# A change to a kernel

A Trainium2 kernel in raw Bass. Each change is traced through the code before it is run; then its result is given, and at the end why.

## The inputs

From the reference program:

~~~python
D_MODEL = 2048
BATCH = 1
SEQ = 256
DEPTH = 1
DEC_BATCH = 8
DEC_SEQ = 8
PAST_LEN = 1024
PAGE_SIZE = 128
N_HEADS = 16
HEAD_DIM = 64
KV_HEADS = 4
NSA_WIDTH = N_HEADS * HEAD_DIM
KV_WIDTH = KV_HEADS * HEAD_DIM
ROT_DIM = HEAD_DIM // 4
ROPE_THETA = 500000.0
L_CMP = 32
STRIDE = 16
CMP_R = L_CMP // STRIDE
CMP_HIDDEN = 128
L_SEL = 64
SEL_RATIO = L_SEL // STRIDE
SEL_INNER = (L_SEL - L_CMP) // STRIDE + 1
TOP_N = 16
WINDOW = 512
WIN_QB = 128
SEL_QB = 32
SGU_WIDTH = D_MODEL // 2
SGU_GROUPS = 8
SGU_GROUP_DIM = SGU_WIDTH // SGU_GROUPS
CHUNK = 128
MIX_WIDTH = NSA_WIDTH + SGU_WIDTH
IN_COLS = NSA_WIDTH + 6 * KV_WIDTH + 3 * N_HEADS + 2 * SGU_WIDTH
N_MEM = 256
MEM_HEADS = 4
MEM_HEAD_DIM = 128
MEM_WIDTH = MEM_HEADS * MEM_HEAD_DIM
N_GROUPS = 4
EXPERTS_PER_GROUP = 4
N_EXPERTS = N_GROUPS * EXPERTS_PER_GROUP
TOP_K_IN_GROUP = 2
EXPERT_FF = 512
EPS = 1e-6
NEG_INF = -1e30
BIG = 1e9
kernel_name = 'nsa_gmlp_hybrid_step'
~~~

The reference program's inputs, by name, type and shape:

~~~text
x_prompt: float32 [1, 256, 2048]
x_sample: float32 [8, 8, 2048]
cache_cmp_k: float32 [1, 80, 128, 4, 64]
cache_cmp_v: float32 [1, 80, 128, 4, 64]
cache_sel_k: float32 [1, 80, 128, 4, 64]
cache_sel_v: float32 [1, 80, 128, 4, 64]
cache_win_k: float32 [1, 8, 512, 4, 64]
cache_win_v: float32 [1, 8, 512, 4, 64]
cache_mem_k: float32 [1, 8, 256, 4, 128]
cache_mem_v: float32 [1, 8, 256, 4, 128]
page_table: int32 [8, 8]
mem_prompt: float32 [1, 256, 2048]
w_in: float32 [1, 2048, 4656]
g_attn_norm: float32 [1, 2048]
pe_cmp_k: float32 [1, 32, 64]
w_cmp_k1: float32 [1, 2048, 128]
w_cmp_k2: float32 [1, 128, 64]
pe_cmp_v: float32 [1, 32, 64]
w_cmp_v1: float32 [1, 2048, 128]
w_cmp_v2: float32 [1, 128, 64]
g_sgu_v: float32 [1, 1024]
w_sgu: float32 [1, 8, 128, 128]
b_sgu: float32 [1, 8, 128]
g_nsa_out: float32 [1, 1024]
g_sgu_out: float32 [1, 1024]
w_out: float32 [1, 2048, 2048]
g_mem_norm: float32 [1, 2048]
g_mem_src: float32 [1, 2048]
w_mem_q: float32 [1, 2048, 512]
w_mem_k: float32 [1, 2048, 512]
w_mem_v: float32 [1, 2048, 512]
w_mem_o: float32 [1, 512, 2048]
g_moe_norm: float32 [1, 2048]
w_router_group: float32 [1, 2048, 4]
w_router_expert: float32 [1, 2048, 16]
w_exp_gate: float32 [1, 16, 2048, 512]
w_exp_up: float32 [1, 16, 2048, 512]
w_exp_down: float32 [1, 16, 512, 2048]
g_final: float32 [2048]
~~~

## The kernel

This version passes the check below. Parts that the changes do not touch are left out, as marked.

~~~python
from contextlib import ExitStack, contextmanager
import concourse.bass as bass
import numpy as np
from concourse import mybir
F32 = mybir.dt.float32
I32 = mybir.dt.int32
ALU = mybir.AluOpType
ACT = mybir.ActivationFunctionType
AX = mybir.AxisListType.X
D = 2048
P = 128
KC = D // P
# ... lines 13 to 15 left out
NS = NB * NT
# ... lines 17 to 36 left out
IN_COLS = 4656
NMEM = 256
MH = 4
# ... lines 40 to 107 left out
def trunk(nc, A, out, scratch, const_at):
    top = ExitStack()
    with top:
# ... lines 111 to 122 left out
        bank = [bank2[i // 2][:, 512 * (i % 2):512 * (i % 2) + 512] for i in range(8)]
# ... lines 124 to 143 left out
            def _(sp):
                sp.dma_start(const[:, :], A["const"]).then_inc(const_loaded, 16)
                for dst, src in ((gain_attn, "g_attn_norm"), (gain_src, "g_mem_src"), (gain_mem, "g_mem_norm"),
                                 (gain_moe, "g_moe_norm")):
                    sp.dma_start(dst[:, :], A[src][0].rearrange("(p c) -> p c", c=KC)).then_inc(const_loaded, 16)
                sp.dma_start(gain_mix[0:64, :], A["g_nsa_out"][0].rearrange("(p c) -> p c", c=KC)).then_inc(const_loaded, 16)
                sp.dma_start(gain_mix[64:128, :], A["g_sgu_out"][0].rearrange("(p c) -> p c", c=KC)).then_inc(const_loaded, 16)
                sp.wait_ge(const_loaded, 16 * 7)
        def norm_transpose(tag, tiles, segs, stores=(), ahead=(), last=()):
            n, ns, width = len(tiles), len(segs), segs[0][1] - segs[0][0]
# ... lines 154 to 156 left out
            with ExitStack() as scope:
                hn = sb(scope, tag + "_hn", [P, 2, D])
                junk = hn[:, 1, 0:width]
# ... lines 160 to 162 left out
                def _(act):
                    for i, (src, _, _, loaded) in enumerate(tiles):
                        if loaded:
                            act.wait_ge(*loaded)
                        for j, (a, b) in enumerate(segs):
                            k = i * ns + j
                            if k:
                                act.wait_ge(squared, k)
                            act.activation(junk, src[:, a:b], ACT.Square,
                                           accum_out=ms[:, k:k + 1]).then_inc(squared, 1)
                    act.wait_ge(scaled, 1)
                    act.activation(ms[:, :], ms[:, :], ACT.Sqrt).then_inc(rooted, 1)
                @block.vector
                def _(dve):
                    own = dve_steps.on(dve)
                    dve.wait_ge(squared, n * ns)
                    dve.tensor_scalar(ms[:, :], ms[:, :], 1.0 / width, EPS, ALU.mult, ALU.add).then_inc(scaled, 1)
# ... lines 180 to 203 left out
                def _(pe):
                    for i in range(n):
                        pe.wait_ge(normed, ns * (i + 1))
                        if i >= 2:
                            pe.wait_ge(drained, 4 * (i - 1))
                        for c in range(KC):
                            mm = pe.transpose(bank[(i % 2) * 4 + c // 4][:, (c % 4) * P:(c % 4) * P + P],
                                              hn[:, i % 2, c:D:KC], ident)
                            if c % 4 == 3:
                                mm.then_inc(turned, 1)
                if stores or ahead or last:
                    @block.sync
                    def _(sp):
                        for dst, src, loaded in ahead:
                            sp.dma_start(dst, src).then_inc(loaded, 16)
                        for i, (dst, rows) in enumerate(stores):
                            sp.wait_ge(normed, ns * (i + 1))
                            sp.dma_start(dst, hn[0:rows, i % 2, :]).then_inc(stored[i % 2], 16)
                        for v in range(2):
                            if stores:
                                sp.wait_ge(stored[v], 16 * ((len(stores) + 1 - v) // 2))
                        for dst, src, loaded in last:
                            sp.dma_start(dst, src).then_inc(loaded, 16)
        def transpose_jobs(tag, jobs, loads=(), after=None):
            turned = [sem(tag + f"_turned{v}") for v in range(2)]
            copied = [sem(tag + f"_copied{v}") for v in range(2)]
            loaded = sem(tag + "_loaded")
            with nc.Block() as block:
                @block.sync
                def _(sp):
                    for dst, src in loads:
                        sp.dma_start(dst, src).then_inc(loaded, 16)
                @block.tensor
                def _(pe):
                    if loads:
                        pe.wait_ge(loaded, 16 * len(loads))
                    if after:
                        pe.wait_ge(*after)
                    for n, (blocks, _) in enumerate(jobs):
                        b = n % 4
                        if n >= 4:
                            pe.wait_ge(copied[n % 2], n // 2 - 1)
                        for rows, cols, off, src in blocks:
                            mm = pe.transpose(bank[b][0:cols, off:off + rows], src, ident[0:rows, 0:rows])
                        mm.then_inc(turned[n % 2], 1)
                def copies(eng, copy, v):
                    for n, (_, pairs) in enumerate(jobs):
                        if n % 2 != v:
                            continue
                        eng.wait_ge(turned[v], n // 2 + 1)
                        for dst, view in pairs:
                            ins = copy(dst, view(bank[n % 4]))
                        ins.then_inc(copied[v], 1)
                @block.scalar
                def _(act):
                    copies(act, act.copy, 0)
                @block.vector
                def _(dve):
                    copies(dve, dve.tensor_copy, 1)
        def project(tag, hT, toks, plan, wbuf, residual=False, chunks=KC, aside=None, first=None, x_loaded=None):
            loaded = [first if first and u == 0 else sem(tag + f"_w_loaded{u}") for u in range(2)]
            ready = [sem(tag + f"_ready{u}") for u in range(2)]
            copied = [sem(tag + f"_copied{u}") for u in range(2)]
            pairs, tile_of, peeled = plan
            def tiles(eng, body):
                if pairs:
                    with eng.Fori(0, pairs) as i:
                        for u in range(2):
                            body(u, i, *tile_of(i, u))
                for n, tile in enumerate(peeled):
                    body(n % 2, pairs + n // 2, *tile)
            with nc.Block() as block:
                @block.sync
                def _(sp):
                    def load(u, i, w, width, dst):
                        sp.wait_ge(ready[u], i * toks)
                        sp.dma_start(wbuf[u][:, 0:chunks, 0:width], w).then_inc(loaded[u], 16)
                    if not first:
                        tiles(sp, load)
                        return
                    if pairs:
                        w, width, _ = tile_of(0, 1)
                        sp.dma_start(wbuf[1][:, 0:chunks, 0:width], w).then_inc(loaded[1], 16)
                        with sp.Fori(1, pairs) as i:
                            for u in range(2):
                                load(u, i, *tile_of(i, u))
                    for n, tile in enumerate(peeled):
                        if pairs or n:
                            load(n % 2, pairs + n // 2, *tile)
                @block.tensor
                def _(pe):
                    def multiply(u, i, w, width, dst):
                        pe.wait_ge(loaded[u], i * 16 + 16)
# ... lines 297 to 304 stand in the diff
                def _(act):
                    if residual:
                        return
                    if aside:
                        act.wait_ge(ready[0], 1)
                        aside(act)
# ... lines 311 to 317 stand in the diff
                    if x_loaded:
                        dve.wait_ge(*x_loaded)
# ... lines 320 to 327 stand in the diff
        w_view = lambda name: A[name][0].rearrange("(p c) n -> p c n", c=KC)
        with ExitStack() as scope:
            hmT = sb(scope, "hmT", [P, KC, NMEM])
            wbuf = [sb(scope, f"w_mem{u}", [P, KC, 512]) for u in range(2)]
            mem_w_loaded = sem("mem_w_loaded")
            with ExitStack() as inner:
                mem_x = sb(inner, "mem_x", [P, 2, D])
                mem_loaded = sem("mem_loaded")
                with nc.Block() as block:
                    @block.sync
                    def _(sp):
                        sp.dma_start(mem_x[:, :, :], A["mem_prompt"][0].rearrange("(r p) n -> p r n", p=P)).then_inc(mem_loaded, 16)
                norm_transpose("mem_src", [(mem_x[:, r, :], gain_src, hmT[:, :, r * P:(r + 1) * P], (mem_loaded, 16))
                                           for r in range(2)], [(0, D)], ahead=[(wbuf[0][:, :, :], w_view("w_mem_k"), mem_w_loaded)])
            project("mem_kv", hmT, 2, (0, None, [
                (w_view("w_mem_k"), 512, lambda r: mem_kv[:, r, 0:512]),
                (w_view("w_mem_v"), 512, lambda r: mem_kv[:, r, 512:1024])]), wbuf, first=mem_w_loaded)
        attn = top.enter_context(ExitStack())
        Z = sb(attn, "Z", [P, TILES, IN_COLS])
        with ExitStack() as scope:
            hT = sb(scope, "hT", [P, KC, TILES * P])
            wbuf = [sb(scope, "w_in0", [P, KC, 512])]
            w_in = w_view("w_in")
            w_in_loaded = sem("w_in_loaded")
            with ExitStack() as inner:
                x0 = sb(inner, "x0", [P, TILES, D])
                x_loaded = sem("x_loaded")
                with nc.Block() as block:
                    @block.sync
                    def _(sp):
                        sp.dma_start(x0[0:NS, 2, :], A["x_sample"].rearrange("b t n -> (b t) n")).then_inc(x_loaded, 16)
                        for r in range(2):
                            sp.dma_start(x0[:, r, :], A["x_prompt"][0, r * P:(r + 1) * P, :]).then_inc(x_loaded, 16)
                    @block.vector
                    def _(dve):
                        dve.memset(x0[NS:P, 2, :], 0.0)
                norm_transpose("attn", [(x0[:, r, :], gain_attn, hT[:, :, r * P:(r + 1) * P], (x_loaded, 48))
                                        for r in range(TILES)], [(0, D)],
                               ahead=[(wbuf[0][:, :, :], w_in[:, :, 0:512], w_in_loaded)])
            wbuf.append(sb(scope, "w_in1", [P, KC, 512]))
            def shift_windows(act):
                for cache, dst in (("cache_win_k", "win_k_s"), ("cache_win_v", "win_v_s")):
                    act.dma_start(out[dst][0, :, 0:WIN - NT].rearrange("b (s t) g d -> b s (t g d)", s=NT),
                                  A[cache][0, :, NT:WIN].rearrange("b (s t) g d -> b s (t g d)", s=NT)).then_inc(window_out, 16)
            project("w_in", hT, TILES, (4, lambda i, u: (w_in[:, :, bass.ds(i * 1024 + u * 512, 512)], 512,
                                                       lambda r: Z[:, r, bass.ds(i * 1024 + u * 512, 512)]), [
                (w_in[:, :, 4096:4608], 512, lambda r: Z[:, r, 4096:4608]),
                (w_in[:, :, 4608:IN_COLS], 48, lambda r: Z[:, r, 4608:IN_COLS])]), wbuf, aside=shift_windows, first=w_in_loaded)
        qT = sb(attn, "qT", [P, 8, TILES * P])
        qrT = sb(attn, "qrT", [P, 8, TILES * P])
        kT = sb(attn, "kT", [P, 4, TILES * P])
        state_out = sem("state_out")
        with ExitStack() as scope:
            QQ = sb(scope, "QQ", [P, TILES, 1024])
            QR = sb(scope, "QR", [P, TILES, 1024])
            vgain = sb(scope, "vgain", [P, SW])
            with ExitStack() as inner:
                ta = sb(inner, "rope_a", [P, 256])
                tb = sb(inner, "rope_b", [P, 256])
                vjunk = sb(inner, "vjunk", [P, SW])
                vms = sb(inner, "vms", [P, TILES])
                q_copied, v_squared, v_scaled, v_rooted = (sem(x) for x in ("q_copied", "v_squared", "v_scaled", "v_rooted"))
                roped, gated, v_ready, vgain_loaded = (sem(x) for x in ("roped", "gated", "v_ready", "vgain_loaded"))
                block = inner.enter_context(nc.Block())
                @block.scalar
                def _(act):
                    own = act_steps.on(act)
                    for r in range(TILES):
                        for c in range(2):
                            a = C_Q + 512 * c
                            for dst in (QR, QQ):
                                act.copy(dst[:, r, 512 * c:512 * c + 512].rearrange("p (j g d) -> p g j d", j=NJ, g=2),
                                         Z[:, r, a:a + 512].rearrange("p (g j d) -> p g j d", j=NJ, g=2)).then_inc(q_copied, 1)
                    own.link(act.activation(Z[:, :, C_U:IN_COLS], Z[:, :, C_U:IN_COLS], ACT.Gelu_apprx_tanh))
                    for r in range(TILES):
                        if r:
                            act.wait_ge(v_squared, r)
                        act.activation(vjunk[:, :], Z[:, r, C_V:C_V + SW], ACT.Square,
                                       accum_out=vms[:, r:r + 1]).then_inc(v_squared, 1)
                    act.activation(Z[:, :, C_G:C_G + 48], Z[:, :, C_G:C_G + 48], ACT.Sigmoid).then_inc(gated, 1)
                    act.wait_ge(v_scaled, 1)
                    act.activation(vms[:, :], vms[:, :], ACT.Sqrt).then_inc(v_rooted, 1)
                @block.vector
                def _(dve):
                    own = dve_steps.on(dve)
                    cos2 = cst("cos2", to="p (r n) -> p r n", r=TILES)
                    sin2 = cst("sin2", to="p (r n) -> p r n", r=TILES)
                    def rope(x, r, n, like):
                        def over(v):
                            while len(v.shape) < len(x.shape):
                                v = v.unsqueeze(1)
                            return v.to_broadcast(list(x.shape[:-1]) + [v.shape[-1]])
                        a, b = like(ta[:, 0:n * ROT]), like(tb[:, 0:n * ROT])
                        dve.tensor_tensor(a, x, over(cos2[:, r, :]), ALU.mult)
                        ix = tuple([slice(None)] * (len(x.shape) - 1))
                        dve.tensor_tensor(b[ix + (slice(0, 8),)], x[ix + (slice(8, 16),)], over(sin2[:, r, 0:8]), ALU.mult)
                        own.link(dve.tensor_tensor(b[ix + (slice(8, 16),)], x[ix + (slice(0, 8),)], over(sin2[:, r, 8:16]), ALU.mult))
                        own.link(dve.tensor_tensor(x, a, b, ALU.add))
                    dve.wait_ge(q_copied, 4 * TILES)
                    for r in range(TILES):
                        rope(QR[:, r, :].rearrange("p (h d) -> p h d", d=HD)[:, :, 0:ROT], r, NH,
                             lambda v: v.rearrange("p (h d) -> p h d", d=ROT))
                        rope(Z[:, r, C_KS:C_KS + 1024].rearrange("p (k h d) -> p k h d", k=2, d=HD)[:, :, 0:NG, 0:ROT], r, 2 * NG,
# ... lines 431 to 433 left out
                    dve.tensor_scalar(vms[:, :], vms[:, :], 1.0 / SW, EPS, ALU.mult, ALU.add).then_inc(v_scaled, 1)
# ... lines 435 to 437 left out
                    for r in range(TILES):
                        v = Z[:, r, C_V:C_V + SW]
# ... lines 440 to 442 left out
                def _(sp):
# ... lines 444 to 448 left out
                    def state(kind, col):
                        for r in range(2):
                            store(out[kind + "_p"][0, 0, r * P:(r + 1) * P].rearrange("r g d -> r (g d)"),
                                         Z[:, r, col:col + KVW])
                    def state_s(kind, col):
                        store(out[kind + "_s"][0].rearrange("b t g d -> (b t) (g d)"),
                                     Z[0:NS, 2, col:col + KVW])
# ... lines 456 to 467 left out
                    for kind, col in (("win_k_s", C_KW), ("win_v_s", C_VW)):
                        for b in range(NB):
                            store(out[kind][0, b, WIN - NT:WIN].rearrange("t g d -> t (g d)"),
                                         Z[b * NT:(b + 1) * NT, 2, col:col + KVW])
                    sp.wait_ge(gated, 1)
                    store(scratch["gates"], Z[0:NS, 2, C_G:C_G + 48])
                    sp.wait_ge(v_ready, TILES)
                    store(out["sgu_v_s"][0].rearrange("b t n -> (b t) n"), Z[0:NS, 2, C_V:C_V + SW])
# ... lines 476 to 479 left out
            for r in range(TILES):
# ... lines 481 to 485 left out
                jobs.append(([(P, P, n * P, Z[:, r, col:col + P]) for n, col in enumerate((C_KS, C_KS + P, C_KW, C_KW + P))],
# ... lines 487 to 498 left out
        with ExitStack() as scope:
# ... lines 500 to 526 left out
            with nc.Block() as block:
# ... lines 528 to 607 left out
                def regroup(eng, copy, v, turn):
# ... lines 609 to 611 left out
                    copy(rawg[0:n, v, :].rearrange("p (g s d) -> p g s d", g=NG, d=HD),
                         raw[0:n, v, :].rearrange("p (s g d) -> p g s d", g=NG, d=HD)).then_inc(regrouped[v], 1)
                def copy_blocks(eng, copy, v, turn, u):
                    wide = 4 * (NSUBP if is_prompt(turn) else P)
                    for k in range(4):
                        q = 2 * k + v
                        eng.wait_ge(sub_turned[v][k // 2], turn * 2 + k % 2 + 1)
                        copy(subT[:, u, q, 0:wide], bank[q % 4][:, 0:wide]).then_inc(sub_copied[v], 1)
                @block.scalar
                def _(act):
                    def step(turn, u, i, left):
                        if left > 0:
                            copy_blocks(act, act.copy, 0, turn + 1, 1 - u)
                        if left > 1:
                            regroup(act, act.copy, 0, turn + 2)
                        cols = NG * NCP if is_prompt(turn) else 2 * NG * NCS
                        act.wait_ge(hid_summed, turn + 1)
                        act.wait_ge(kv_made, turn)
                        act.activation(hid[:, 0:cols], bank[4][:, 0:cols], ACT.Silu, bias=pe_bias[:, u:u + 1]).then_inc(hid_ready, 1)
                    act.wait_ge(pe_ready, 1)
                    regroup(act, act.copy, 0, 0)
                    copy_blocks(act, act.copy, 0, 0, 0)
                    regroup(act, act.copy, 0, 1)
                    turns(act, step)
# ... lines 636 to 671 left out
        with ExitStack() as scope:
# ... lines 673 to 680 left out
            with nc.Block() as block:
                @block.sync
                def _(sp):
                    for h in range(NH):
                        sp.dma_start(gates_ht[h * NT:(h + 1) * NT, :, :],
                                     scratch["gates"][:, 3 * h:3 * h + 3].rearrange("(b t) c -> t b c", b=NB)).then_inc(gates_loaded, 16)
                @block.vector
                def _(dve):
# ... lines 689 to 709 left out
                    own.link(dve.tensor_tensor(ps[:, 0], inner[:, :, :, 0], inner[:, :, :, 1], ALU.add))
                    own.link(dve.tensor_tensor(ps[:, 1], ps[:, 0], inner[:, :, :, 2], ALU.add))
# ... lines 712 to 724 left out
                def _(act):
                    act.wait_ge(cmp_centred, 1)
                    act.activation(pc[:, :, :], sc[:, :, :], ACT.Exp).then_inc(cmp_exp, 1)
                @block.tensor
                def _(pe):
                    pe.wait_ge(bd_ready, 8)
                    for b in range(NB):
                        for c in range(2):
                            mm = pe.matmul(bank[0][:, NCS * b:NCS * b + NCS], q_bd[:, c, b, :], kcT[:, c, NCS * b:NCS * b + NCS],
                                           start=(c == 0), stop=(c == 1))
                    mm.then_inc(cmp_scored, 1)
                    pe.wait_ge(cmp_prob, 1)
                    pe.matmul(bank[1][:, 0:NB * NCS], cst("group"), pc[:, :, :].rearrange("p b n -> p (b n)"),
                              start=True, stop=True).then_inc(cmp_grouped, 1)
                    pe.wait_ge(cmp_gated, 1)
                    for b in range(NB):
                        mm = pe.transpose(bank[2 + b // 4][0:NCS, (b % 4) * P:(b % 4) * P + P], sc[:, b, :], ident)
                    mm.then_inc(cmp_turned, 1)
        with ExitStack() as scope:
# ... lines 744 to 767 left out
            with nc.Block() as block:
                @block.sync
                def _(sp):
                    def load(b, u, i, left):
                        ids = [sp.value_load(pages[0:1, bass.ds(b * NPG + j, 1)], min_val=0, max_val=A["cache_sel_k"].shape[1] - 1)
                               for j in range(NPG)]
                        for kind in "kv":
                            if kind == "k":
                                sp.wait_ge(k_turned[1], b * 3)
                                to, done = k_in[:, :, :], k_loaded
                            else:
                                sp.wait_ge(o_made[u], i)
                                to, done = v_in[:, u, :, :], v_loaded[u]
                            for j in range(NPG):
                                sp.dma_start(to[:, j, :], A["cache_sel_" + kind][0, bass.ds(ids[j], 1)].rearrange("o p g d -> (o p) (g d)")).then_inc(done, 16)
                            sp.dma_start(to[:, NPG:12, :], A["cache_win_" + kind][0, bass.ds(b, 1)].rearrange("o (n p) g d -> p (o n) (g d)", p=P)).then_inc(done, 16)
                    samples(sp, load)
# ... lines 785 to 789 left out
                def _(pe):
# ... lines 791 to 816 left out
                    def step(b, u, i, left):
                        if left:
                            scores(b + 1)
                        for n, blocks in enumerate(PBLOCKS):
# ... lines 821 to 824 left out
                            for k, (slot, off, width) in enumerate(blocks):
                                mm = pe.transpose(bank[6 + n % 2][0:width, k * P:k * P + P], s[:, u, off:off + width], ident)
# ... lines 827 to 833 left out
                        for c in range(2):
                            cols = slice(c * P, c * P + P)
                            terms = [(v_in[:, u, n, cols], pT[:, n, :]) for n in range(8)] \
                                + [(Z[0:NS, 2, C_VS + c * P:C_VS + c * P + P], pT[0:NS, 8, :])] \
                                + [(v_in[:, u, 8 + n, cols], pT[:, 9 + n, :]) for n in range(4)] \
                                + [(Z[0:NS, 2, C_VW + c * P:C_VW + c * P + P], pT[0:NS, 13, :])] \
# ... lines 840 to 847 left out
                def copy_keys(eng, copy, v, b):
                    for n, (c, m) in enumerate(KBLOCKS):
                        if n % 2 == v:
                            eng.wait_ge(k_turned[v], b * 3 + n // 2 + 1)
                            copy(keyT[:, c, 512 * m:512 * m + 512], bank[4 + v]).then_inc(k_copied[v], 1)
                BRANCHES = ((0, S_W), (S_W, S_W + WIN + NS))
                @block.scalar
                def _(act):
# ... lines 856 to 860 left out
                    def values(b):
                        act.copy(vc_now[:, :], vc[:, bass.ds(b, 1), :].rearrange("p o n -> p (o n)")).then_inc(vc_ready, 1)
                    copy_keys(act, act.copy, 0, 0)
                    values(0)
                    copy_keys(act, act.copy, 0, 1)
                    exps(0, 0)
                    def step(b, u, i, left):
                        for n, blocks in enumerate(PBLOCKS):
# ... lines 869 to 871 left out
                            for k in part:
                                act.copy(pT[0:NS, blocks[k][0], :], bank[6 + n % 2][0:NS, k * P:k * P + P])
                            a, z, slot = full[0], full[-1] + 1, blocks[full[0]][0]
                            act.copy(pT[:, slot:slot + z - a, :], bank[6 + n % 2][:, a * P:z * P].rearrange("p (k r) -> p k r", r=P)).then_inc(p_copied, 1)
# ... lines 876 to 879 left out
                        if left > 1:
                            copy_keys(act, act.copy, 0, b + 2)
                    samples(act, step)
                @block.vector
                def _(dve):
# ... lines 885 to 888 left out
                    def take(b, u):
# ... lines 890 to 892 left out
                        for a, width, src, mask in (
# ... lines 894 to 897 left out
                            dst = s[:, u, a:a + width]
                            if a == 0:
                                dst = dst.rearrange("p (k l) -> p k l", l=LSEL)
                            ins = dve.scalar_tensor_tensor(out=dst, in0=src, scalar=SCALE, in1=mask, op0=ALU.mult, op1=ALU.add)
# ... lines 902 to 942 left out
        with ExitStack() as scope:
# ... lines 944 to 950 left out
            turned, copied = sem("p_turned"), sem("p_copied")
# ... lines 952 to 960 left out
            with nc.Block() as block:
                @block.tensor
                def _(pe):
                    def scores(n):
                        r, g, kind = STEPS[n]
                        c, half = g // 2, slice(64 * (g % 2), 64 * (g % 2) + 64)
# ... lines 967 to 969 left out
                        if kind == 0:
                            if n >= 2:
                                pe.wait_ge(o_taken, n - 1)
                            for j in range(NJ):
                                pe.matmul(bank[4][:, NCP * j:NCP * j + NCP], qT[half, 4 * c + j, rows], kcT_p[half, c, :],
                                          start=True, stop=True)
                        for j in range(NJ):
                            mm = pe.matmul(bank2[kind][:, SEQ * j:SEQ * j + keys], qrT[half, 4 * c + j, rows],
                                           kT[half, 2 * kind + c, 0:keys], start=True, stop=True)
                        mm.then_inc(scored, 1)
                    def finish(n):
# ... lines 981 to 984 left out
                        for m, blocks in enumerate(blocks_of(r, kind)):
                            k = BEFORE[n] + m
                            if k >= 2:
                                pe.wait_ge(copied, k - 1)
                            for y, (_, src, width) in enumerate(blocks):
                                mm = pe.transpose(bank[6 + k % 2][0:width, y * P:y * P + P], src, ident)
                            mm.then_inc(turned, 1)
                        pe.wait_ge(copied, BEFORE[n + 1])
# ... lines 993 to 995 left out
                        for j in range(NJ):
                            for kt in range(r + 1):
                                mm = pe.matmul(bank[5][:, (kind * NJ + j) * HD:(kind * NJ + j) * HD + HD], pT[:, slot(r, kind, j, kt), :],
                                               Z[:, kt, col + HD * g:col + HD * g + HD], start=(kt == 0), stop=(kt == r))
# ... lines 1000 to 1010 left out
                def _(act):
# ... lines 1012 to 1021 left out
                    for n, (r, g, kind) in enumerate(STEPS):
                        for m, blocks in enumerate(blocks_of(r, kind)):
                            act.wait_ge(turned, BEFORE[n] + m + 1)
                            w, first = blocks[0][2], blocks[0][0]
                            act.copy(pT[0:w, first:first + len(blocks), :],
                                     bank[6 + (BEFORE[n] + m) % 2][0:w, 0:len(blocks) * P].rearrange("p (k r) -> p k r", r=P)).then_inc(copied, 1)
# ... lines 1028 to 1030 left out
                def _(pool):
                    for n, (r, g, kind) in enumerate(STEPS):
                        if kind == 0:
                            c_mul = cst("cmp_mul", to="p (r k) -> p r k", r=2)[:, r, :].unsqueeze(1).to_broadcast([P, NJ, NCP])
                            pool.wait_ge(exp_c_ready, n // 2 + 1)
                            pool.tensor_tensor(s_c[:, :, :], s_c[:, :, :], c_mul, ALU.mult).then_inc(c_ready, 1)
                @block.vector
                def _(dve):
                    own = dve_steps.on(dve)
                    def take(n):
# ... lines 1041 to 1044 left out
                        if kind == 0:
                            c_add = cst("cmp_add", to="p (r k) -> p r k", r=2)[:, r, :].unsqueeze(1).to_broadcast([P, NJ, NCP])
                            dve.scalar_tensor_tensor(out=s_c[:, :, :], in0=bank[4][:, 0:NJ * NCP].rearrange("p (j k) -> p j k", j=NJ),
                                                     scalar=SCALE, in1=c_add, op0=ALU.mult, op1=ALU.add)
                        dve.scalar_tensor_tensor(out=s[:, kind, :, 0:keys], in0=bank2[kind][:, :].rearrange("p (j k) -> p j k", j=NJ)[:, :, 0:keys],
                                                 scalar=SCALE, in1=causal, op0=ALU.mult, op1=ALU.add).then_inc(s_taken, 1)
# ... lines 1051 to 1056 left out
                    def weigh(n):
# ... lines 1058 to 1066 left out
                        gate = Z[:, r, C_G + 12 * g:C_G + 12 * g + 12].rearrange("p (j c) -> p c j", c=3)
# ... lines 1068 to 1077 left out
                        if kind == 0:
                            own.link(dve.tensor_tensor(o_part[:, 0, :], o_part[:, 0, :], o_part[:, 2, :], ALU.add))
                        else:
                            own.link(dve.tensor_tensor(mix[:, r, 256 * g:256 * g + 256], o_part[:, 0, :], o_part[:, 1, :], ALU.add))
# ... lines 1082 to 1086 left out
        with ExitStack() as scope:
# ... lines 1088 to 1104 left out
            with nc.Block() as block:
                @block.gpsimd
                def _(pool):
                    pool.memset(mix[NS:P, 2, :], 0.0)
                @block.vector
                def _(dve):
# ... lines 1111 to 1118 left out
                    for r in range(TILES):
                        rows = P if r < 2 else NS
                        dve.wait_ge(mixed, r + 1)
                        for g in range(SG):
                            bias = bT[:, g:g + 1] if r < 2 else rep[:, SG * NT + g:SG * NT + g + 1]
                            b = (0, 2, 5)[r] + g // 4
                            dve.scalar_tensor_tensor(out=mix[0:rows, r, SW + P * g:SW + P * g + P], in0=bank[b][0:rows, P * (g % 4):P * (g % 4) + P],
                                                     scalar=bias, in1=Z[0:rows, r, C_U + P * g:C_U + P * g + P], op0=ALU.add, op1=ALU.mult)
                @block.tensor
                def _(pe):
# ... lines 1129 to 1133 left out
                    for r in range(TILES):
# ... lines 1135 to 1137 left out
                        for g in range(SG):
                            b = (0, 2, 5)[r] + g // 4
                            lhsT = wsT[:, g, :] if r < 2 else bd[:, g].rearrange("p b t -> p (b t)")
                            mm = pe.matmul(bank[b][0:rows, P * (g % 4):P * (g % 4) + P], lhsT,
                                           Z[0:rows, r, C_V + P * g:C_V + P * g + P], start=True, stop=True)
# ... lines 1143 to 1149 left out
        wbuf = [sb(w_out_scope, f"w_out{u}", [P, KC, 512]) for u in range(2)]
        with nc.Block() as block:
            @block.sync
            def _(sp):
                sp.dma_start(x[0:NS, 2, :], A["x_sample"].rearrange("b t n -> (b t) n")).then_inc(x_again, 16)
                sp.dma_start(x[:, 0:2, :], A["x_prompt"][0].rearrange("(r p) n -> p r n", p=P)).then_inc(x_again, 16)
                sp.dma_start(wbuf[0][:, :, :], w_view("w_out")[:, :, 0:512]).then_inc(w_out_loaded, 16)
            @block.vector
            def _(dve):
                dve.memset(x[NS:P, 2, :], 0.0)
        norm_transpose("mix", [(mix[:, r, :], gain_mix, mixT[:, :, r * P:(r + 1) * P], None) for r in range(TILES)],
                       [(0, SW), (SW, D)])
        with ExitStack() as scope:
            w_out = w_view("w_out")
            project("w_out", mixT, TILES, (2, lambda i, u: (w_out[:, :, bass.ds(i * 1024 + u * 512, 512)], 512,
                                                          lambda r: x[:, r, bass.ds(i * 1024 + u * 512, 512)]), []), wbuf, residual=True, first=w_out_loaded, x_loaded=(x_again, 32))
        w_out_scope.close()
        mix_scope.close()
        with ExitStack() as era:
            o_mT = sb(era, "o_mT", [P, MH, TILES * P])
            with ExitStack() as scope:
# ... lines 1171 to 1175 left out
                with ExitStack() as inner:
                    hT = sb(inner, "hT_mem", [P, KC, TILES * P])
                    w_q = sb(inner, "w_q", [P, KC, MW])
                    wq_loaded, hq_made = sem("wq_loaded"), sem("hq_made")
                    norm_transpose("mem", [(x[:, r, :], gain_mem, hT[:, :, r * P:(r + 1) * P], None) for r in range(TILES)], [(0, D)],
# ... lines 1181 to 1183 left out
                    with nc.Block() as block:
                        @block.tensor
                        def _(pe):
                            pe.wait_ge(wq_loaded, 16)
                            for h in range(MH):
                                for c in range(KC):
                                    mm = pe.matmul(bank[h][:, 0:TILES * P], w_q[:, c, h * MD:(h + 1) * MD], hT[:, c, :],
                                                   start=(c == 0), stop=(c == KC - 1))
                                mm.then_inc(hq_made, 1)
                        @block.vector
                        def _(dve):
                            for h in range(MH):
                                dve.wait_ge(hq_made, h + 1)
                                dve.tensor_copy(hqT[:, h, :], bank[h][:, 0:TILES * P])
# ... lines 1198 to 1211 left out
                copied = [sem(f"m_copied{v}") for v in range(2)]
# ... lines 1213 to 1217 left out
                with nc.Block() as block:
                    @block.tensor
                    def _(pe):
                        pe.wait_ge(m_v_loaded, 16 * NB)
                        for n in range(4):
# ... lines 1223 to 1234 left out
                            for m, blocks in enumerate(BLOCKS[n]):
                                k = M_BEFORE[n] + m
                                if k >= 2:
                                    pe.wait_ge(copied[k % 2], k // 2)
# ... lines 1239 to 1241 left out
                            for v in range(2):
                                pe.wait_ge(copied[v], half_up(M_BEFORE[n + 1], v))
# ... lines 1244 to 1257 left out
                    def copy_blocks(eng, copy, v, n):
                        for m, blocks in enumerate(BLOCKS[n]):
                            k = M_BEFORE[n] + m
                            if k % 2 == v:
                                eng.wait_ge(turned[v], k // 2 + 1)
                                copy(pT[:, blocks[0][0]:blocks[-1][0] + 1, :],
                                     bank[2 + v][:, 0:len(blocks) * P].rearrange("p (k r) -> p k r", r=P)).then_inc(copied[v], 1)
                    @block.scalar
                    def _(act):
                        for n in range(4):
                            act.wait_ge(max_ready, n + 1)
                            for j in range(PARTS[n]):
                                act.activation(s[:, j, :], s[:, j, :], ACT.Exp, bias=stat[:, 0, j:j + 1],
                                               accum_out=stat[:, 1, j:j + 1]).then_inc(exp_ready, 1)
                            copy_blocks(act, act.copy, 0, n)
# ... lines 1273 to 1302 left out
            with ExitStack() as scope:
                wbuf = [sb(scope, f"w_o{u}", [P, MH, 512]) for u in range(2)]
                w_o = A["w_mem_o"][0].rearrange("(c p) n -> p c n", p=P)
                project("w_mem_o", o_mT, TILES, (2, lambda i, u: (w_o[:, :, bass.ds(i * 1024 + u * 512, 512)], 512,
                                                                lambda r: x[:, r, bass.ds(i * 1024 + u * 512, 512)]), []), wbuf,
                        residual=True, chunks=MH)
# ... lines 1309 to 1323 left out
        with ExitStack() as scope:
            w_r = sb(scope, "w_r", [P, KC, 20])
            wr_loaded = sem("r_wr_loaded")
            hT = sb(scope, "hT_moe", [P, KC, TILES * P])
            norm_transpose("moe", [(x[:, r, :], gain_moe, hT[:, :, r * P:(r + 1) * P], None) for r in range(TILES)], [(0, D)],
# ... lines 1329 to 1348 left out
            with nc.Block() as block:
                @block.tensor
                def _(pe):
                    pe.wait_ge(wr_loaded, 32)
                    for r in range(TILES):
                        for c in range(KC):
                            mm = pe.matmul(bank[0][:, 20 * r:20 * r + 20], hT[:, c, r * P:(r + 1) * P], w_r[:, c, :],
                                           start=(c == 0), stop=(c == KC - 1))
                    mm.then_inc(logits_made, 1)
                    pe.wait_ge(sel_ready, 1)
                    for r in range(TILES):
                        for q in range(r):
                            pe.matmul(bank[1][:, NE * r:NE * r + NE], cst("ones"), sel[:, 2, q, :], start=(q == 0), stop=False)
                        pe.matmul(bank[1][:, NE * r:NE * r + NE], cst("tri_strict"), sel[:, 2, r, :], start=(r == 0), stop=True)
                    for q in range(TILES):
                        mm = pe.matmul(bank[1][:, 3 * NE:4 * NE], cst("ones"), sel[:, 2, q, :], start=(q == 0), stop=(q == TILES - 1))
                    mm.then_inc(rank_made, 1)
                @block.scalar
                def _(act):
                    act.wait_ge(g_centred, 1)
                    act.activation(eg[:, :, :], eg[:, :, :], ACT.Exp).then_inc(g_exp, 1)
                    act.wait_ge(e_centred, 1)
                    act.activation(m[:, 5, :], m[:, 4, :], ACT.Exp).then_inc(e_exp, 1)
                @block.vector
                def _(dve):
# ... lines 1374 to 1378 left out
                    dve.tensor_scalar(blank[:, :, 2:3].rearrange("p n o -> p (n o)").bitcast(I32),
                                      cst("token")[:, 0:1].to_broadcast([P, 49]), float(2 * TILES * P), None, ALU.add).then_inc(blank_ready, 1)
# ... lines 1381 to 1401 left out
                    L(dve.scalar_tensor_tensor(out=fl[:, 1], in0=oh[:, 1], scalar=NEG, in1=fl[:, 0], op0=ALU.mult, op1=ALU.add))
# ... lines 1403 to 1410 left out
                    L(dve.tensor_tensor(sel[:, 2], sel[:, 0], sel[:, 1], ALU.add))
                    dve.tensor_tensor(sel[:, 2], sel[:, 2], wide(cst("valid"), NE), ALU.mult).then_inc(sel_ready, 1)
                    dve.wait_ge(e_exp, 1)
                    L(dve.tensor_scalar(m[:, 6, :], m[:, 5, :], 1.0, None, ALU.add))
# ... lines 1415 to 1419 left out
                    for k in range(2):
# ... lines 1421 to 1424 left out
                        L(dve.tensor_tensor(pos[:, 1, :], pos[:, 1, :], pos[:, 0, :], ALU.add))
                        for n in range(1, TILES):
                            L(dve.tensor_scalar(pos[:, 2, :], pos[:, 0, :], n * P - 0.5, float((NE - 1) * P), ALU.is_gt, ALU.mult))
                            L(dve.tensor_tensor(pos[:, 1, :], pos[:, 1, :], pos[:, 2, :], ALU.add))
                        dve.tensor_copy(pos_i[:, k, :], pos[:, 1, :])
                        dve.tensor_copy(row[:, :, k, 0].bitcast(I32), cst("token"))
                        L(dve.tensor_scalar(row[:, :, k, 2].bitcast(I32), cst("token"), float(k * TILES * P), None, ALU.add))
# ... lines 1432 to 1436 left out
                    L(dve.tensor_tensor(cnt[:, 1:2], cnt[:, 1:2], cnt[:, 2:3], ALU.add))
                    L(dve.tensor_scalar(pairs[0:1, 0:1], cnt[0:1, 1:2], NE / 2.0, NE / 2.0, ALU.mult, ALU.add))
                @block.gpsimd
                def _(pool):
                    pool.wait_ge(blank_ready, 1)
                    pool.dma_start(scratch["slots"].rearrange("(n p) c -> p n c", p=P), blank[:, :, :]).then_inc(blanked, 16)
                    pool.wait_ge(blanked, 16)
                    pool.wait_ge(rows_ready, 1)
                    for k in range(2):
                        for r in range(TILES):
                            rows = P if r < 2 else NS
                            pool.indirect_dma_start(out=scratch["slots"], out_offset=bass.IndirectOffsetOnAxis(ap=pos_i[0:rows, k, r:r + 1], axis=0),
                                                    in_=row[0:rows, r, k, :], in_offset=None).then_inc(slotted, 16)
                    pool.wait_ge(slotted, 16 * 2 * TILES)
        with ExitStack() as scope:
            slot = sb(scope, "slot", [P, 2, 4])
            rows_in = sb(scope, "rows_in", [P, 2, D])
            hT = sb(scope, "hT_e", [P, 2, KC, P])
# ... lines 1455 to 1468 left out
            with nc.Block() as block:
                @block.sync
                def _(sp):
                    n = sp.value_load(pairs[0:1, 0:1], min_val=NE // 2, max_val=TILES * NE // 2)
                    with sp.Fori(1, n * 2) as turn:
                        for used, loads in expert_loads(turn % NE):
                            sp.wait_ge(used, turn)
                            for dst, src, loaded in loads:
                                sp.dma_start(dst, src).then_inc(loaded, 16)
# ... lines 1478 to 1498 left out
                def _(pe):
# ... lines 1500 to 1508 left out
                    def step(turn, u, i):
                        pe.wait_ge(h_copied, turn * 4 + 4)
                        for q in range(4):
                            pe.wait_ge(gu_loaded[q], turn * 32 + 32)
                            for c in range(4 * q, 4 * q + 4):
                                pe.matmul(bank[4], hT[:, u, c, :], w_g[:, c, :], start=(c == 0), stop=(c == KC - 1))
                                mm = pe.matmul(bank[5], hT[:, u, c, :], w_u[:, c, :], start=(c == 0), stop=(c == KC - 1))
# ... lines 1516 to 1532 left out
                def _(act):
                    def step(turn, u, i):
                        act.wait_ge(gu_used[3], turn + 1)
                        act.wait_ge(act_ready, turn)
                        act.activation(gate[:, :], bank[4], ACT.Silu).then_inc(silu_ready, 1)
                        act.wait_ge(a_turned, turn + 1)
                        act.copy(actT[:, :, :], bank[6].rearrange("p (k r) -> p k r", k=4)).then_inc(a_copied, 1)
                        act.wait_ge(d_used[3], turn + 1)
                        act.wait_ge(y_stored, turn * 16)
                        for n in range(2):
                            act.copy(y[:, 512 * n:512 * n + 512], bank[n]).then_inc(y_copied_a, 1)
                    turns(act, step)
                @block.vector
                def _(dve):
                    def drain(turn, u):
                        for q in range(4):
                            dve.wait_ge(h_turned, turn * 4 + q + 1)
                            dve.tensor_tensor(hT[:, u, 4 * q:4 * q + 4, :], bank[6 + q % 2].rearrange("p (c r) -> p c r", c=4),
# ... lines 1551 to 1562 left out
        with ExitStack() as scope:
# ... lines 1564 to 1570 left out
            with nc.Block() as block:
# ... lines 1572 to 1588 left out
                def _(dve):
                    own = dve_steps.on(dve)
                    def add(r):
                        rows = P if r < 2 else NS
                        dve.wait_ge(y_loaded[r], 32)
                        own.link(dve.tensor_tensor(x[0:rows, r, :], x[0:rows, r, :], y2[0:rows, 0, r, :], ALU.add))
                        dve.tensor_tensor(x[0:rows, r, :], x[0:rows, r, :], y2[0:rows, 1, r, :], ALU.add).then_inc(summed, 1)
# ... lines 1596 to 1602 left out
                    for r in range(TILES + 1):
                        if r < TILES:
                            add(r)
                        if r >= 1:
                            finish(r - 1)
                        if r < TILES:
                            dve.wait_ge(squared, r + 1)
                            dve.tensor_scalar(ms[:, r:r + 1], ms[:, r:r + 1], 1.0 / D, EPS, ALU.mult, ALU.add).then_inc(scaled, 1)
                @block.scalar
                def _(act):
                    for r in range(TILES):
                        act.wait_ge(summed, r + 1)
                        if r:
                            act.wait_ge(squared, r)
                        act.activation(junk[:, :], x[:, r, :], ACT.Square, accum_out=ms[:, r:r + 1]).then_inc(squared, 1)
                        act.wait_ge(scaled, r + 1)
                        act.activation(ms[:, r:r + 1], ms[:, r:r + 1], ACT.Sqrt).then_inc(rooted, 1)
# ... lines 1620 to 1642 left out
~~~

## The check

Each version is built for the chip and then run in the instruction-level simulator with its race detector on. The run must end, and the outputs must be finite and agree with the reference within bounds. A version can fail by a data race, a semaphore race, a deadlock, NaN or inf, wrong values, a read of memory that it has not written, or a refusal by the build. The simulator fills memory that was never written with NaN and refuses most reads of bytes that still belong to an earlier tile.

## Change 1, to the kernel above

~~~diff
--- before.py
+++ after.py
@@ -297,8 +297,13 @@
                         pe.wait_ge(copied[u], i * toks)
                         for r in range(toks):
                             for c in range(chunks):
-                                mm = pe.matmul(bank[4 * u + r][:, 0:width], hT[:, c, r * P:(r + 1) * P],
-                                               wbuf[u][:, c, 0:width], start=(c == 0), stop=(c == chunks - 1))
+                                if r < 2:
+                                    mm = pe.matmul(bank[4 * u + r][:, 0:width], hT[:, c, r * P:(r + 1) * P],
+                                                   wbuf[u][:, c, 0:width], start=(c == 0), stop=(c == chunks - 1))
+                                    continue
+                                for h in range(2):
+                                    mm = pe.matmul(bank[4 * u + r][64 * h:64 * h + 64, 0:width // 2], hT[:, c, r * P:r * P + NS],
+                                                   wbuf[u][:, c, h * (width // 2):(h + 1) * (width // 2)], start=(c == 0), stop=(c == chunks - 1))
                             mm.then_inc(ready[u], 1)
                     tiles(pe, multiply)
                 @block.scalar
@@ -311,7 +316,12 @@
                     def take(u, i, w, width, dst):
                         for r in range(0, toks, 2):
                             act.wait_ge(ready[u], i * toks + r + 1)
-                            act.copy(dst(r), bank[4 * u + r][:, 0:width]).then_inc(copied[u], 1)
+                            if r < 2:
+                                act.copy(dst(r), bank[4 * u + r][:, 0:width]).then_inc(copied[u], 1)
+                                continue
+                            half = width // 2
+                            act.copy(dst(r)[0:NS, 0:half], bank[4 * u + r][0:NS, 0:half])
+                            act.copy(dst(r)[0:NS, half:width], bank[4 * u + r][64:128, 0:half]).then_inc(copied[u], 1)
                     tiles(act, take)
                 @block.vector
                 def _(dve):
@@ -320,8 +330,13 @@
                     def take(u, i, w, width, dst):
                         for r in range(0, toks) if residual else range(1, toks, 2):
                             dve.wait_ge(ready[u], i * toks + r + 1)
+                            if residual and r < 2:
+                                dve.tensor_tensor(dst(r), bank[4 * u + r][:, 0:width], dst(r), ALU.add).then_inc(copied[u], 1)
+                                continue
                             if residual:
-                                dve.tensor_tensor(dst(r), bank[4 * u + r][:, 0:width], dst(r), ALU.add).then_inc(copied[u], 1)
+                                half = width // 2
+                                dve.tensor_tensor(dst(r)[0:NS, 0:half], bank[4 * u + r][0:NS, 0:half], dst(r)[0:NS, 0:half], ALU.add)
+                                dve.tensor_tensor(dst(r)[0:NS, half:width], bank[4 * u + r][64:128, 0:half], dst(r)[0:NS, half:width], ALU.add).then_inc(copied[u], 1)
                                 continue
                             dve.tensor_copy(dst(r), bank[4 * u + r][:, 0:width]).then_inc(copied[u], 1)
                     tiles(dve, take)
~~~

### Trace

1. The diff, hunk by hunk.
- Hunk 1 (TensorE `multiply`): for r = 2 one matmul per chunk becomes two, h = 0 and 1. They write `bank[4u+2][64h:64h+64, 0:width//2]` from `hT[:, c, 256:256+NS]` and half of `wbuf[u]`'s columns. `ready[u]` stays on the last `mm`.
- Hunk 2 (ScalarE `take`): for r = 2 one copy becomes two, into `dst(2)[0:NS, 0:half]` and `dst(2)[0:NS, half:width]`, from partitions 0:NS and 64:128 of the bank. `copied[u]` rides on the second.
- Hunk 3 (VectorE `take`, residual): for r = 2 one add becomes two, with the same views. `copied[u]` rides on the second.

2. Constants and callers. NS = NB·NT = 8·8 = 64. TILES is 3: `(x_loaded, 48)` matches three loads, and `(0, 2, 5)[r]` has three entries. `mem_kv` has toks = 2, so r stays at 0 or 1 and that call is unchanged. `w_in` (toks 3, not residual) meets hunks 1 and 2. `w_out` and `w_mem_o` (residual) meet hunks 1 and 3. `w_in` runs first.

3. Are the new matmul operands legal? The stationary operand is [128, 64] fp32 in SBUF. The moving operand is [128, 256], or [128, 24] for the peeled tile of width 48. The output is 64 partitions starting at 0 or 64, at most 256 fp32 columns, inside one bank. The Trainium skill (TensorE: Matmul & The Clock Gate) lets the output's start partition be 0, 32, 64 or 96 and takes it as the column tile. Shapes and starts conform.

4. Do two open groups in one bank clear each other's bits? The order is c=0 h=0 (start), c=0 h=1 (start), c=1 h=0, c=1 h=1, up to c = chunks - 1. The Trainium skill (PSUM — Partial Sum Buffer) states that a first matmul clears bits over the bank only in the quadrants it writes. It also states that groups in different quadrants are independent, and that different column tiles may use one bank together.
- h=0 writes partitions 0 to 63, quadrants 0 and 1.
- h=1 writes partitions 64 to 127, quadrants 2 and 3.
- The h=1 start therefore leaves the h=0 bits set, and c=1 h=0 accumulates.
Both halves use row tile 0, so the warning on different row tiles does not apply. The sums are right.

5. Semaphore counts. `mm.then_inc(ready[u], 1)` fires once per r, on that r's last matmul, which for r = 2 is the h=1 matmul of the last chunk. Matmuls complete in program order, so the h=0 group is finished by then. For `w_in`, u=0:
- Trip i=0: ScalarE waits for ready ≥ 1 and ≥ 3, VectorE for ≥ 2.
- Trip i=2: the waits are 7, 9 and 8.
- Peeled tile i=4: the waits are 13, 15 and 14.
`copied[u]` still gains three per trip, and `pe.wait_ge(copied[u], i * toks)` asks for 0, 3, 6, 9, 12. The first new copy carries no increment. It precedes the incrementing copy in ScalarE's strict FIFO queue, on the same engine and bank, and writes disjoint columns of `Z`. No count changes and no cycle appears.

6. Are the ScalarE and VectorE views legal? The second copy reads PSUM partitions 64:128 and writes SBUF partitions 0:64, 64 each, both quadrant-aligned. The Trainium skill does not say outright whether a ScalarE copy may shift its start partition, so this stays a possible refusal and is not shown by any printed line. In hunk 3 each add has one PSUM input and one SBUF input, so the rule on two SBUF inputs in different quadrants is not touched. `dst(r)` inside `Fori` holds a `bass.ds` slice that is now sliced again. How the builder treats that is not printed.

7. Which bytes lose their writer? Before, `act.copy(dst(r), bank[4 * u + r][:, 0:width])` wrote all 128 partitions of `Z[:, 2, ...]`. Rows 64:128 held the projection of padding rows zeroed by `dve.memset(x0[NS:P, 2, :], 0.0)`. Now both copies write `dst(r)[0:NS, ...]`. VectorE's non-residual loop is `range(1, toks, 2)`, which is r = 1 only. So `Z[64:128, 2, 0:4656]` receives no write from `project`.

8. Does another line write those rows? `Z = sb(attn, "Z", [P, TILES, IN_COLS])` is allocated just before the scope. The printed code from there through the `w_in` call touches `x0`, `hT`, `wbuf` and the window outputs. The only memset in that stretch is on `x0`. `norm_transpose` has lines left out, but its arguments in that call name `x0`, `gain_attn` and `hT`, not `Z`. The stretch from `project("w_in", ...)` to the next ScalarE body is printed without a gap and writes nothing to `Z`.

9. Who reads them first? The next ScalarE body runs `act.copy(dst[:, r, ...], Z[:, r, a:a + 512].rearrange(...))` for r in `range(TILES)`, over all partitions.
- r=0 and r=1: eight copies read fully written rows.
- r=2, c=0, dst = QR: the copy reads `Z[0:128, 2, C_Q:C_Q+512]`, of which partitions 64 to 127 were never written under the name `Z`.
The definition of `sb` is left out. Earlier scopes that held `hmT`, `w_mem0`, `w_mem1` and `mem_x` closed before `Z` was allocated, so those bytes may still belong to one of them. Tile 2 of `Z` spans bytes 37,248 to 55,872 of its row, and C_Q+512c adds up to 4,096. The closed scope covered 16,384 + 2·32,768 + 16,384 = 98,304 bytes at four bytes per element. If `Z` starts where `hmT` started, the read lands on `w_mem0` bytes (16,384 to 49,152), which its DMA had written. That is a read of an earlier tile's bytes, which the simulator refuses. If the bytes are fresh, they hold NaN and are still unwritten memory.

10. Further readers of the same rows. `act.activation(Z[:, :, C_U:IN_COLS], ..., ACT.Gelu_apprx_tanh)`, the Square of `Z[:, r, C_V:C_V + SW]`, the Sigmoid over `Z[:, :, C_G:C_G + 48]`, the rope on `Z[:, r, C_KS:C_KS + 1024]` and the transposes of `Z[:, r, col:col + P]` all span 128 partitions at r = 2. The fault is met on every schedule.

11. The residual calls. `dve.memset(x[NS:P, 2, :], 0.0)` writes the padding rows of `x`, so hunk 3 leaves them at zero and written. Later full reads such as `x[:, r, :]` are covered. The two adds touch disjoint columns, 0:256 and 256:512, so neither reads the other's output. Columns 256:512 of bank 4u+2 are no longer written and no longer read. This part closes.

12. Weighing. The interleaved groups, the semaphore counts and the residual path hold. A build refusal over the partition shift or the nested slice would come earlier, but no printed line or rule shows one. The certain fault is the full-partition read of `Z[64:128, 2, :]`, first by the query copy at r = 2. NaN on the way is the lesser alternative, arising only if those bytes are fresh and the read is let through. The forecast is a stop at that read of unwritten or stale memory.

Verdict before the run: it reads memory that it has not written, or goes out of bounds (chance of passing: 4 in 100).

### Result

The version read memory that it had not written, or went out of bounds.

~~~text
RuntimeError: Attempt to read data for sbuf tensor Z (id: 20) accessed memory that's potentially conflicting with
  - w_mem0 (line 112, 
~~~

## Trying a fix

Steps 7 to 9 found this fault: the message's read of `Z` that conflicts with `w_mem0` is a full-partition read of tile 2, whose rows 64:128 lost their writer. The message is cut after line 112. The repair is to write those rows once, as zeros.

~~~diff
--- before.py
+++ after.py
@@ -377,4 +377,5 @@
                     def _(dve):
                         dve.memset(x0[NS:P, 2, :], 0.0)
+                        dve.memset(Z[NS:P, 2, :], 0.0)
                 norm_transpose("attn", [(x0[:, r, :], gain_attn, hT[:, :, r * P:(r + 1) * P], (x_loaded, 48))
                                         for r in range(TILES)], [(0, D)],
~~~

The memset covers all 4656 columns of `Z[64:128, 2, :]` and repeats the zeros which the padding projection gave. `Z` is already allocated, the block ends before any projection, and `take` writes only rows 0:64 there, so no write overlaps and no count or space total changes. `x` has its own memset. What remains is a hidden fault in the interleaved groups or the residual adds. Chance of passing: 86 in 100.

The patched version passed the check.

The run confirms that writing `Z[64:128, 2, :]` closes the fault, and build and simulator accept the split matmuls, copies and adds together; the patched version was not run on a chip. It is a cure and gives up nothing of the change. The forecast's "the block ends before any projection" is false: `project("mem_kv", ...)` precedes it, though without touching `Z`. That the padding projection gave zeros rests partly on left-out lines of `norm_transpose`.

## Why change 1 failed

The deciding rule comes from the check: most reads of bytes that still belong to an earlier tile are refused, and this copy's read is one of them. Before the change, `act.copy(dst(r), bank[4 * u + r][:, 0:width])` filled all 128 partitions of tile 2 and so protected the full-height readers.

On a chip the read would return stale bytes in the padding rows (not run). The printed stores of tile 2 stay within rows 0:NS of `Z`, but the consumers of the transposed padding are partly left out, so harm is not settled.

The trace in hindsight. Steps 7, 8 and 10, on which the verdict rests, hold. Step 9's total for the closed scope is short: it leaves out `hn`, `sb(scope, tag + "_hn", [P, 2, D])`, which `norm_transpose` allocates while `mem_x` is live. That does not move `w_mem0`. Steps 7 and 9 decided the case. The recount holds: 2·4656·4 = 37,248, 3·4656·4 = 55,872, 98,304 for the four tensors step 9 names, and waits of 13, 15 and 14.

Step 9 rested on guesses: that `Z` starts where `hmT` started, that C_Q is 0, and that the unprinted `sb` gives four-byte elements, which step 3 also assumed. The message fits that placement and settles stale bytes over NaN.

The patched version keeps the partition-shifted copy and the nested slice of step 6 and the interleaved groups of step 4, and it passed the check with them.

To carry over. When a change narrows the partitions that a copy writes into a buffer, list every later reader of that buffer and check whether it still spans the dropped partitions. Then, for the reads that the check refuses, either those rows get their own writer under the buffer's name before the first of them, or every such reader is narrowed to the partitions still written.
